# A change to a kernel

A Trainium2 kernel in raw Bass. Each change is traced through the code before it is run; then its result is given, and at the end why.

## The inputs

From the reference program:

~~~python
D_MODEL = 1024
BATCH = 1
SEQ = 1024
DEPTH = 1
DEC_BATCH = 1
DEC_SEQ = 512
PAST_LEN = 128
GRID_W = 64
N_BRANCH = 3
BRANCH_W = D_MODEL // 2
NA_HEAD_DIM = 64
NA_HEADS = BRANCH_W // NA_HEAD_DIM
NA_KH = 8
NA_KW = 16
NA_QC = 16
NA_KB = NA_QC + NA_KW
NA_NCB = GRID_W // NA_QC
DN_HEAD_DIM = 128
DN_HEADS = BRANCH_W // DN_HEAD_DIM
DN_CHUNK = 64
CONV_W = 4
LRU_WIDTH = BRANCH_W
LRU_BLOCKS = 8
LRU_BLOCK_W = LRU_WIDTH // LRU_BLOCKS
LRU_C = 8.0
D_FF = 4 * D_MODEL
SPLIT_SIZES = (3 * BRANCH_W, 3 * BRANCH_W, BRANCH_W, 2 * DN_HEADS, 2 * DN_HEADS, LRU_WIDTH, LRU_WIDTH, N_BRANCH * D_MODEL)
D_IN_PROJ = sum(SPLIT_SIZES)
NORM_EPS = 1e-6
kernel_name = "hybrid_na_gdn_rglru_encoder"
~~~

The reference program's inputs, by name, type and shape:

~~~text
x_prompt: float32 [1, 1024, 1024]
x_sample: float32 [1, 512, 1024]
norm1: float32 [1, 1024]
w_in: float32 [1, 1024, 7696]
na_rpb: float32 [1, 8, 15, 31]
dn_conv_w: float32 [1, 4, 1536]
dn_a_log: float32 [1, 2, 4]
dn_dt_bias: float32 [1, 2, 4]
dn_norm: float32 [1, 128]
lru_conv_w: float32 [1, 4, 512]
lru_conv_b: float32 [1, 512]
lru_w_r: float32 [1, 2, 8, 64, 64]
lru_b_r: float32 [1, 2, 512]
lru_w_i: float32 [1, 2, 8, 64, 64]
lru_b_i: float32 [1, 2, 512]
lru_lam: float32 [1, 2, 512]
w_br: float32 [1, 3, 512, 1024]
w_out: float32 [1, 1024, 1024]
norm2: float32 [1, 1024]
w_mlp1: float32 [1, 1024, 4096]
w_mlp2: float32 [1, 4096, 1024]
norm_f: float32 [1024]
~~~

## The kernel

This version passes the check below. Parts that the changes do not touch are left out, as marked.

~~~python
from contextlib import ExitStack
import concourse.bass as bass
import numpy as np
from concourse import mybir
F32 = mybir.dt.float32
F32R = mybir.dt.float32r
U8 = mybir.dt.uint8
ACT = mybir.ActivationFunctionType
ALU = mybir.AluOpType
AX = mybir.AxisListType
P = 128
D = 1024
KD = D // P
SEG = [(0, 1024), (1024, 512)]
# ... lines 15 to 28 left out
HEADS = 4
# ... lines 30 to 42 left out
class Space:
# ... lines 44 to 54 left out
    def over(self, first, second, shape, dt, other):
        with self.nc.sbuf_tensor(f"{self.name}_{first}", [P] + list(shape), dt) as t:
# ... lines 57 to 65 left out
def mm3(pe, out, w_hi, w_lo, x_hi, x_lo, first, last):
    pe.matmul(out, w_hi, x_hi, start=first, stop=False)
# ... lines 68 to 81 left out
class Chain:
    def __init__(self, eng, sem, i, per):
        self.eng, self.sem, self.i, self.per, self.n = eng, sem, i, per, 0
    def add(self, ins):
        ins.then_inc(self.sem, 1)
        self.n += 1
        return ins
    def link(self, ins):
        self.add(ins)
        self.wait()
    def wait(self):
        self.eng.wait_ge(self.sem, self.i * self.per + self.n)
    def end(self):
        assert self.n == self.per, self.n
def log1p_steps(dve, c, e, z, z2, acc):
    c.link(dve.tensor_scalar(z2, e, 2.0, None, ALU.add))
    c.link(dve.reciprocal(z, z2))
    c.link(dve.tensor_tensor(z, z, e, ALU.mult))
    c.link(dve.tensor_tensor(z2, z, z, ALU.mult))
    c.link(dve.tensor_scalar(acc, z2, 2.0 / 17, 2.0 / 15, ALU.mult, ALU.add))
    for n in (13, 11, 9, 7, 5, 3, 1):
        c.link(dve.tensor_tensor(acc, acc, z2, ALU.mult))
        c.link(dve.tensor_scalar(acc, acc, 2.0 / n, None, ALU.add))
    c.link(dve.tensor_tensor(acc, acc, z, ALU.mult))
# ... lines 106 to 146 left out
def conv_steps(dve, c, out, xpad, cw, bias=None):
    for j in range(CW):
        for o, (b, n) in zip((0, 1024 + 3), SEG):
# ... lines 150 to 152 left out
            elif j == 0:
# ... lines 154 to 157 left out
def front(nc, sources, gain, w, proj, o_t, conv_w, conv_b, w_r, b_r, w_i, b_i, lam, u_hi, u_lo, ident, ones, rpb, v_mid, near,
# ... lines 159 to 173 left out
    R = 2 * HEADS
# ... lines 175 to 177 left out
    DN_UNITS = [(i, n) for i in range(HEADS) for n in (1, 0, 2)]
# ... lines 179 to 194 left out
    with Space(nc, "pj") as s:
# ... lines 196 to 215 left out
        xq, yd, th, squares, roots = (s.sb(v, shape) for v, shape in (
            ("xq", [2, PADW]), ("yd", [NYB, T]), ("th", [T]), ("squares", [T]), ("roots", [NTB, TB])))
# ... lines 218 to 270 left out
        def _(sp):
# ... lines 272 to 370 left out
            for p in range(NSL + 1):
# ... lines 372 to 380 left out
                if c is not None:
# ... lines 382 to 387 left out
                    conv_load(sp, xq[:, c % 2], proj[TILE_DN + n * HEADS + i], xq_in[c % 2])
# ... lines 389 to 422 left out
        def _(pool):
            def low_square(g):
# ... lines 425 to 428 left out
                pool.tensor_tensor(sq_lo[:, g % 2], squares[:, tb * TB:(tb + 1) * TB], sq_hi[:, g % 2].bitcast(F32),
# ... lines 430 to 467 left out
        def _(act):
            def high_square(g):
# ... lines 470 to 473 left out
                act.copy(sq_hi[:, g % 2], squares[:, tb * TB:(tb + 1) * TB]).then_inc(dn_high, 1)
# ... lines 475 to 521 left out
            for p in range(1, NSL + 1):
# ... lines 523 to 591 left out
                if c is not None and DN_UNITS[c][1] < 2:
# ... lines 593 to 602 left out
                    act.activation(squares[:], yd[:, c % NYB], ACT.Square).then_inc(dn_square, 1)
# ... lines 604 to 682 left out
        def _(dve):
# ... lines 684 to 715 left out
            c = Chain(dve, chain, 0, 1 + 2 + LOG1P_STEPS + 4)
# ... lines 717 to 719 left out
            c.link(dve.tensor_scalar(lt[:, 0], lmf, -1.0, None, ALU.mult))
            c.link(dve.tensor_tensor(lt[:, 1], lt[:, 0], lmf, ALU.max))
# ... lines 722 to 724 left out
            c.link(dve.tensor_scalar(lt[:, 0], lt[:, 0], 0.0, None, ALU.max))
            c.link(dve.tensor_tensor(sp2[:], sp2[:], lt[:, 0], ALU.add))
# ... lines 727 to 730 left out
            c.end()
# ... lines 732 to 750 left out
            def decays():
                c = Chain(dve, dchain, 0, 7 + LOG1P_STEPS)
                dve.wait_ge(dprm_in, 32)
                dve.wait_ge(a_in, 16)
                c.link(dve.tensor_scalar(ar[r96, :], ar[r96, :], dt[r96, :], None, ALU.add))
                c.link(dve.scalar_tensor_tensor(t1[r96, :], ar[r96, :], -1.0, ar[r96, :], ALU.mult, ALU.max))
# ... lines 757 to 759 left out
                c.link(dve.scalar_tensor_tensor(t1[r96, :], ar[r96, :], 0.0, t1[r96, :], ALU.max, ALU.add))
                dve.wait_ge(decay_exp, 1)
                c.link(dve.tensor_scalar(t1[r96, :], t1[r96, :], ea[r96, :], -1.0, ALU.mult, ALU.mult))
# ... lines 763 to 765 left out
                c.link(dve.tensor_scalar(br[r96, :], br[r96, :], 1.0, 0.5, ALU.add, ALU.mult))
                dve.sem_inc(sums, 2)
                c.end()
            dve.wait_ge(zeroed, 3)
            for p in range(1, NSL + 1):
                if not is_gate[p - 1]:
# ... lines 772 to 782 left out
                    elif 2 * NH_PAIR <= tiles[p - 1] < 3 * NH_PAIR:
# ... lines 784 to 799 left out
                if i is not None:
# ... lines 801 to 803 left out
                    cc = Chain(dve, conv_chain, i, 2 * CW)
                    conv_steps(dve, cc, xc, xpad, cw[:, i], cb[:, i:i + 1])
                    dve.sem_inc(conv_done, 1)
                    cc.end()
# ... lines 808 to 813 left out
                if p == DECAY + 3:
                    dve.wait_ge(g_turned, 1)
                    for kind, (src, o) in enumerate(((0, 0), (1, HEADS), (2, 0), (2, HEADS))):
                        dve.tensor_copy(cols[:, :, kind, :], turned_g[:, src * C + o * NT:src * C + (o + HEADS) * NT]
                                        .rearrange("p (h t) -> p h t", h=HEADS))
# ... lines 819 to 824 left out
                if c is not None:
# ... lines 826 to 830 left out
                    dc = Chain(dve, dn_chain, c, 2 * CW)
                    conv_steps(dve, dc, yd[:, c % NYB], xq[:, c % 2], dcw[:, c])
                    dve.sem_inc(dn_conv, 1)
                    dc.end()
# ... lines 835 to 857 left out
def decay_columns(dve, c, cols, col, ncol, cx, gq, lnb, sb):
    c.link(dve.tensor_copy(col, cols))
# ... lines 860 to 868 left out
def decay_row(g_rows, h, d):
    return g_rows[bass.ds(h + d * (2 * HEADS + HEADS), 1), :].to_broadcast([P, T])
def attention(nc, proj, v_mid, bias_t, o_t, ident, masks, dn_y, g_rows, cols, ahead, oz):
# ... lines 872 to 888 left out
        return sum(group(x) is not None for x in range(u + 1))
# ... lines 890 to 894 left out
    with Space(nc, "na") as s:
# ... lines 896 to 982 left out
        def _(pe):
            def score(u):
# ... lines 985 to 989 left out
                elif j == 0 and g == 1:
# ... lines 991 to 1042 left out
        def _(dve):
            dve.tensor_scalar(lnb[:], cols[:, :, 2:4], 1e-30, None, ALU.max).then_inc(d_rates, 1)
            for u in range(U + 2):
# ... lines 1046 to 1076 left out
                if u == DCOL_AT:
                    dve.wait_ge(dg_in, 32)
                    dc = Chain(dve, d_chain, 0, 9)
# ... lines 1080 to 1082 left out
                    dc.end()
# ... lines 1084 to 1134 left out
    def keep(n, tile, pattern, base, step, fill=0.0):
# ... lines 1136 to 1151 left out
        keep(n + 2, blocks, [[-2 * m, P // (2 * m)], [0, m]], -d * m, 1)
        keep(n + 3, blocks, [[2 * m, P // (2 * m)], [0, m]], m - 1 + d * m, -1)
        pool.wait_ge(chain, n + 4)
        pool.tensor_copy(join[:, d], work[:]).then_inc(chain, 1)
        n += 5
    pool.wait_ge(chain, n)
DCHAINS = [(d, g) for g in range(len(SEG)) for d in range(2)]
STEPS = SEG[0][1] // P
BOTH = SEG[1][1] // P
NG6 = 2 * NTB
ORDER = (0, 3, 4, 5, 1, 2)
GRAMS = (2, 0, 1)
PREP = (4, 5, 0, 1, 3, 2)
NS = 3 * NG6
NTR = 2 * NG6
U_LAG, T_LAG = 2, 4
Q32 = tuple(slice(32 * q, 32 * q + 32) for q in range(4))
SUM_AT, SQUARES_AT, LENGTHS_AT, MEAN_AT, ROOT_AT, DIAG_AT = 0, 3, 4, 5, 7, 7
SPREAD_AT, NORM_AT, GATE_AT = (9, 11, 13), (10, 12, 14), 14
COLUMNS_AT, CEXP_AT = 1, 9
TURN_AT = (0, 3, 6, 9, 12, 15)
TOKEN_AT = ((0, 1), (3, 4), (6, 7), (9, 10), (12, 13), (15, 16))
INCL_AT = {8: 4, 10: 5, 12: 0, 14: 1}
STRICT_LAST = (4, 5, 0)
STRICT_MID = {0: 1, 1: 2}
STRICT_END = {0: 3}
INCL_END = {3: 3, 4: 2}
AMAT_IN = {0: (4, 5), 1: (0, 1), 2: (3, 2)}
QK_IN = {0: (4, 5), 1: (0, 1), 5: (3, 2)}
CUT_IN, WIDE_IN, ZTANH_IN, ZGATE_IN, SPREAD_IN = 2, 3, 4, 6, 7
EG_IN = (5, 6)
SOLVE = 2 + 2 * 14
FIRST_BRANCH = 2
EARLY = BW // P * NTB
def early_piece(early, q):
    qk2, am = early[0:2]
    b = qk2[:, 0] if q < EARLY // 2 else am[:]
    q = q % (EARLY // 2)
    return b.rearrange("p a b n -> p (a b n)")[:, q * TB:(q + 1) * TB]
def early_weights(early):
    return early[2][:, 0].rearrange("p d t -> p (d t)")[:, 2 * T - TB:2 * T]
def strided(buf, at, dims):
    a = buf[:]
    return bass.AP(tensor=a.tensor, offset=a.offset + at, ap=[a.ap[0]] + dims)
def deltanet(nc, proj, dn_y, g_rows, cols, masks, ahead, o_t, norm_w, ident, ones, oz, w_br):
    strict, incl, join = masks
    UN = [(tg, d) for tg in range(NTB) for d in range(2)]
    with Space(nc, "dn") as s:
        names = ("y_in0", "y_in1", "z_in", "g_in", "prm_in", "stored", "out_done", "chain",
                 "kt_mm", "kt_ev", "cols_in", "cexp", "eg", "qd", "gram", "mask_s", "mask_i", "exp_s", "exp_i", "am_done", "qk_done",
                 "cleared", "cut_a", "cut_d", "wide", "solve", "spread", "un0_d0", "un0_d1", "un0_late", "tn0_act", "tn0_pool",
                 "s_mm", "s_ev", "u_mm", "u_ev", "t_mm", "t_ev", "ks", "r", "new_mm", "new_ev", "o_mm", "o_ev", "st_mm", "st_ev",
                 "osum", "osq", "oss", "omean", "orr", "oroot", "odiag", "obc", "onorm", "zt", "gated", "s0", "blank", "seen", "early_in")
        S = {x: s.sem(x) for x in names}
        y2, gq, kb, col2, ncol2, cx2, lnb, sb2 = ahead
        with nc.sbuf_tensor("dn_th", [P, T], F32) as th:
            pass
        st = s.sb("st", [4, P])
        rb, nb = s.sb("rb", [4, P]), s.sb("nb", [4, P])
        dd0 = kb[:].rearrange("p (a j) n -> p a j n", j=4)
        kd, bv = (kb[:, 2 * NT * x:2 * NT * (x + 1)].rearrange("p (d t) n -> p d t n", d=2) for x in range(2))
        qk2 = s.sb("qk", [2, NG6, 4, P])
# ... lines 1214 to 1218 left out
        c1, c2, sol = s.sb("c1", [32, 32]), s.sb("c2", [32, 32]), s.sb("sol", [32, 32])
        part = s.sb("part", [2 * 56])
# ... lines 1221 to 1243 left out
        def o_bank(step, j):
            return j if step < BOTH else 2 + j
        def done(i, step, j):
            return i * 24 + K_OF[(step, j)] + 1
        def last_step(step, j):
            return step == SEG[DCHAINS[j][1]][1] // P - 1
        def read(i, step, j):
            return i * 20 + K_READ.index((step, j)) + 1
        def kept(i, step, j):
            return i * 20 + K_KEPT.index((step, j)) + 1
# ... lines 1254 to 1260 left out
        def _(sp):
# ... lines 1262 to 1276 left out
            def store(i):
                sp.wait_ge(S["out_done"], i + 1)
                sp.dma_start(flat(o_t[dsl(i + HEADS)].rearrange("a p n -> p a n")), oc[0]).then_inc(S["stored"], 16)
# ... lines 1280 to 1282 left out
            for i in range(HEADS - 1):
# ... lines 1284 to 1286 left out
                    store(i - 1)
                    load_z(i)
            kb = BW // P
            def load_early(q):
                tb, k = divmod(q, kb)
                sp.dma_start(early_piece(early, q), o_t[FIRST_BRANCH * kb + k, :, tb * TB:(tb + 1) * TB]).then_inc(S["early_in"], 16)
            sp.wait_ge(S["o_mm"], (HEADS - 1) * 24)
            sp.dma_start(early_weights(early).rearrange("p (k n) -> p k n", k=kb),
                         w_br.rearrange("b (k p) n -> p b k n", p=P)[:, FIRST_BRANCH, :, 0:P]).then_inc(S["early_in"], 16)
            for q in range(EARLY // 2):
                load_early(q)
            store(HEADS - 2)
            load_z(HEADS - 1)
            sp.wait_ge(S["s_mm"], NS * HEADS)
            for q in range(EARLY // 2, EARLY):
                load_early(q)
            sp.wait_ge(S["early_in"], 16 * (EARLY + 1))
            sp.wait_ge(S["prm_in"], 16)
            sp.wait_ge(S["stored"], 16 * HEADS)
        @block.gpsimd
        def _(pool):
            def masked(out, i, n, mask):
                tg, d = UN[n]
                return pool.tensor_tensor(out, four(gq[:, i % 2, d, tg * TB:(tg + 1) * TB]),
                                          mask[:, d].unsqueeze(1).to_broadcast([P, 4, P]), ALU.add)
            def decayed_queries(i):
                for d in range(2):
                    pool.wait_ge(S["eg"], i * 2 + d + 1)
                    if d == 0:
                        pool.wait_ge(S[f"y_in{i % 2}"], i // 2 * 48 + 48)
                    pool.tensor_tensor(gq[:, i % 2, d], gq[:, i % 2, d], y2[:, i % 2, 0], ALU.mult).then_inc(S["qd"], 1)
            def solve(i):
                c = Chain(pool, S["solve"], i, SOLVE)
                both = [528, 2]
                pool.wait_ge(S["wide"], i + 1)
                if i:
                    pool.wait_ge(S["spread"], 2 * i)
                squares = [both, [32, 16], [1, 16]]
                c.link(pool.tensor_copy(strided(sol, 0, squares), strided(c2, 0, squares)))
                c.link(pool.memset(strided(sol, 0, [both, [33, 16]]), 1.0))
                for j in range(1, 15):
                    n = 15 - j
                    term = strided(part, 0, [[j * n, 2], [n, j], [1, n]])
                    right = strided(sol, j + 1, [both, [32, j], [1, n]])
                    c.link(pool.tensor_tensor(term, strided(sol, j, [both, [32, j], [0, n]]),
                                              strided(c2, 33 * j + 1, [both, [0, j], [1, n]]), ALU.mult))
                    c.link(pool.tensor_tensor(right, right, term, ALU.add))
                c.end()
            def place(i):
                pool.wait_ge(S["spread"], 2 * i + 1)
                if i:
                    pool.wait_ge(S["t_ev"], i * NTR)
                    pool.wait_ge(S["u_mm"], i * NS)
                for q in Q32:
                    pool.tensor_copy(by_direction(tn, q, 1)[:, :, :, q], compact(c1, q, 1)).then_inc(S["tn0_pool"], 1)
                pool.wait_ge(S["tn0_pool"], 4 * i + 4)
            for buf in (c1, sol):
                pool.memset(flat(buf[:]), 0.0).then_inc(S["cleared"], 1)
            for buf in (un, tn):
                pool.memset(buf[:].rearrange("p a j n -> p (a j n)"), 0.0).then_inc(S["cleared"], 1)
            pool.wait_ge(S["cleared"], 4)
            pool.sem_inc(S["mask_s"], NG6)
            pool.sem_inc(S["mask_i"], NG6)
            solve(0)
            place(0)
            for i in range(HEADS):
                if i + 1 == HEADS:
                    decayed_queries(i)
                    continue
                pool.wait_ge(S["g_in"], (i + 1) * 32 + 32)
                if i:
                    pool.wait_ge(S["o_mm"], i * 24)
                for n in PREP:
                    masked(qk2[:, (i + 1) % 2, n], i + 1, n, incl).then_inc(S["mask_i"], 1)
                decayed_queries(i)
                for k, n in enumerate(ORDER):
                    pool.wait_ge(S["s_mm"], i * NS + 2 * NG6 + k + 1)
                    masked(am[:, n], i + 1, n, strict).then_inc(S["mask_s"], 1)
                solve(i + 1)
                place(i + 1)
        @block.scalar
        def _(act):
            def out_squares(h):
                act.wait_ge(S["osum"], h + 1)
                act.activation(th[:], oc[0], ACT.Square).then_inc(S["osq"], 1)
            def out_root(h):
                act.wait_ge(S["orr"], h + 1)
                act.activation(ors[:], orr[:], ACT.Sqrt).then_inc(S["oroot"], 1)
            def column_exp(i):
                act.wait_ge(S["cols_in"], i + 1)
                act.activation(flat(cx2[:, i % 2]), flat(cx2[:, i % 2]), ACT.Exp).then_inc(S["cexp"], 1)
            def exponentials(i, n, buf, bias, sign, done):
                tg, d = UN[n]
                act.wait_ge(S["cols_in"], i + 1)
                for j in range(4):
                    t = 4 * tg + j
                    last = act.activation(buf[:, j], buf[:, j], ACT.Exp, bias=bias[:, i % 2, d, t:t + 1], scale=sign)
                last.then_inc(done, 1)
            def strict_decays(i, n):
                act.wait_ge(S["mask_s"], i * NG6 + ORDER.index(n) + 1)
                exponentials(i, n, am[:, n], sb2, -1.0, S["exp_s"])
            def incl_decays(i, n):
                act.wait_ge(S["mask_i"], prepared(i, n))
                exponentials(i, n, qk2[:, i % 2, n], ncol2, 1.0, S["exp_i"])
            def row_decays(i, d):
                act.wait_ge(S["mask_s"], i * NG6 + NG6)
                act.wait_ge(S["mask_i"], i * NG6 + NG6)
                act.wait_ge(S["cols_in"], i + 1)
                act.activation(gq[:, i % 2, d], gq[:, i % 2, d], ACT.Exp).then_inc(S["eg"], 1)
            def cut_blocks(i):
# ... lines 1397 to 1400 left out
                else:
                    act.wait_ge(S["cleared"], 4)
                for q in Q32:
                    act.copy(compact(c1, q, 0), by_direction(am, q, 0)[:, :, :, q]).then_inc(S["cut_a"], 1)
            def place(i):
                act.wait_ge(S["spread"], 2 * i + 1)
                if i:
                    act.wait_ge(S["new_mm"], (i - 1) * 24 + 4 * BOTH)
                    act.wait_ge(S["u_mm"], i * NS)
                else:
                    act.wait_ge(S["cleared"], 4)
                for q in Q32:
                    act.copy(by_direction(un, q, 0)[:, 0:NTB:2, :, q], compact(c1, q, 0)[:, 0:NTB:2]).then_inc(S["un0_d0"], 1)
                act.wait_ge(S["spread"], 2 * i + 2)
                for q in Q32:
                    act.copy(by_direction(tn, q, 0)[:, :, :, q], compact(c2, q, 0)).then_inc(S["tn0_act"], 1)
            def main(i, more):
# ... lines 1418 to 1426 left out
                    if k < NG6:
                        last = act.copy(sbuf_s[k % 4], ps[:, k % 2])
                    else:
                        for x, y in parts(k // NG6, UN[ORDER[k % NG6]][1]):
                            last = act.copy(sbuf_s[k % 4][x, :, y], ps[x, k % 2, :, y])
                    last.then_inc(S["s_ev"], 1)
                    if T_LAG <= k < NTR + T_LAG:
                        turned(k - T_LAG)
                    if i and k == SQUARES_AT:
                        out_squares(i - 1)
                    if i and k == ROOT_AT:
                        out_root(i - 1)
                    if k == CEXP_AT and more:
                        column_exp(i + 1)
                    if k in INCL_AT and more:
                        incl_decays(i + 1, INCL_AT[k])
                act.wait_ge(S["stored"], i * 16 + 16)
                if more:
                    for n in STRICT_LAST:
                        strict_decays(i + 1, n)
                for step in range(STEPS):
                    for j, d, t in live_chains(step):
                        act.wait_ge(S["new_mm"], done(i, step, j))
                        act.copy(nb[:, j], ps[:, j, 1]).then_inc(S["new_ev"], 1)
                    if more and step in STRICT_MID:
                        strict_decays(i + 1, STRICT_MID[step])
                    if more and step == CUT_IN:
                        cut_blocks(i + 1)
                    for j, d, t in live_chains(step):
                        act.wait_ge(S["o_mm"], done(i, step, j))
                        if step < BOTH and not last_step(step, j):
                            act.wait_ge(S["st_ev"], kept(i, step, j))
                        act.copy(oc[d][:, t * P:(t + 1) * P], ps[:, o_bank(step, j), 3]).then_inc(S["o_ev"], 1)
                    if more:
                        if step in STRICT_END:
                            strict_decays(i + 1, STRICT_END[step])
                        if step in INCL_END:
                            incl_decays(i + 1, INCL_END[step])
                        if step in EG_IN:
                            row_decays(i + 1, EG_IN.index(step))
                    if step == ZTANH_IN:
                        act.wait_ge(S["z_in"], i * 16 + 16)
                        act.wait_ge(S["onorm"], NTB * i)
                        act.activation(work[:], zt, ACT.Tanh, scale=0.5).then_inc(S["zt"], 1)
                if more:
                    place(i + 1)
            act.sem_inc(S["cexp"], 1)
            act.sem_inc(S["exp_s"], NG6)
            act.sem_inc(S["exp_i"], NG6)
            for d in range(2):
                row_decays(0, d)
            cut_blocks(0)
            place(0)
            for i in range(HEADS - 1):
                main(i, True)
            main(HEADS - 1, False)
            act.wait_ge(S["o_ev"], HEADS * 24)
        @block.tensor
        def _(pe):
            def out_lengths(h):
                pe.wait_ge(S["osq"], h + 1)
                for t in range(NT):
# ... lines 1489 to 1514 left out
            def main(i, more):
                if i:
                    pe.wait_ge(S["st_ev"], i * 20)
                    pe.wait_ge(S["o_ev"], i * 24)
# ... lines 1519 to 1552 left out
                                                 stop=True, tile_position=(x.start, x.start))
                        last.then_inc(S["u_mm"], 1)
                        if k in TURN_AT:
                            token_major(i, TURN_AT.index(k))
                        if i and k == LENGTHS_AT:
                            out_lengths(i - 1)
                        if i and k in SPREAD_AT:
                            out_spread(i - 1, SPREAD_AT.index(k))
                    if T_LAG <= step < NTR + T_LAG:
                        k = step - T_LAG
                        n = ORDER[k % NG6]
                        pe.wait_ge(S["u_ev"], i * NS + k + 1)
                        if k >= 2:
                            pe.wait_ge(S["t_ev"], i * NTR + k - 1)
                        for j in range(4):
                            last = pe.transpose(ps[:, 4 + 2 * (k % 2), j], un[:, n, j], ident[:])
                        last.then_inc(S["t_mm"], 1)
                pe.wait_ge(S["s_ev"], i * NS + NS)
                pe.wait_ge(S["kt_ev"], i * 12 + 12)
                pe.wait_ge(S["t_ev"], i * NTR + NTR)
                if more:
                    pe.wait_ge(S["u_ev"], i * NS + NS - 1)
                    gram(i + 1, 0)
                pe.wait_ge(S["u_ev"], i * NS + NS)
                pe.wait_ge(S["s0"], i + 1)
                pe.wait_ge(S["qd"], i * 2 + 2)
                for step in range(STEPS):
                    live = live_chains(step)
                    if step:
                        for j, d, t in live:
                            pe.wait_ge(S["st_ev"], kept(i, step - 1, j))
                            if step <= BOTH:
                                pe.wait_ge(S["o_ev"], done(i, step - 1, j))
                            pe.matmul(ps[:, j, 0], y2[:, i % 2, 1, t * P:(t + 1) * P], st[:, j], start=True, stop=True).then_inc(S["ks"], 1)
                    for j, d, t in live:
                        if step:
                            pe.wait_ge(S["r"], read(i, step, j))
                        pe.matmul(ps[:, j, 1], un[:, 2 * (t // 4) + d, t % 4], rb[:, j] if step else bv[:, d, t],
                                  start=True, stop=True).then_inc(S["new_mm"], 1)
                    if more and step < 2:
                        gram(i + 1, 1 + step)
                    for j, d, t in live:
                        pe.wait_ge(S["new_ev"], done(i, step, j))
                        if not last_step(step, j):
                            pe.matmul(ps[:, j, 2], kd[:, d, t], nb[:, j], start=True, stop=True).then_inc(S["st_mm"], 1)
                        if step == BOTH:
                            pe.wait_ge(S["o_ev"], done(i, step - 1, 2 + j))
                        if step > BOTH:
                            pe.wait_ge(S["o_ev"], done(i, step - 1, j))
                        o = ps[:, o_bank(step, j), 3]
                        if step:
                            pe.matmul(o, st[:, j], gq[:, i % 2, d, t * P:(t + 1) * P], start=True, stop=False)
                        pe.matmul(o, nb[:, j], qk2[:, i % 2, 2 * (t // 4) + d, t % 4], start=step == 0, stop=True).then_inc(S["o_mm"], 1)
            for x in range(NTB):
                gram(0, x)
            for i in range(HEADS - 1):
                main(i, True)
            main(HEADS - 1, False)
        @block.vector
        def _(dve):
            def out_sum(h):
                dve.wait_ge(S["o_ev"], h * 24 + 24)
                dve.tensor_tensor(oc[0], oc[0], oc[1], ALU.add).then_inc(S["osum"], 1)
            def out_mean(h):
                dve.wait_ge(S["oss"], h + 1)
                dve.tensor_scalar(oms[:], ps[:, 3, 0, 0:NT], 1.0 / P, EPS, ALU.mult, ALU.add).then_inc(S["omean"], 1)
                dve.wait_ge(S["omean"], h + 1)
                dve.reciprocal(orr[:], oms[:]).then_inc(S["orr"], 1)
            def out_diag(h):
                dve.wait_ge(S["oroot"], h + 1)
                dve.tensor_tensor(diag, ident[:].unsqueeze(1).to_broadcast([P, NT, P]),
                                  ors[:].unsqueeze(2).to_broadcast([P, NT, P]), ALU.mult).then_inc(S["odiag"], 1)
            def out_norm(h, tb):
                dve.wait_ge(S["obc"], NTB * h + tb + 1)
                dve.scalar_tensor_tensor(three(oc[0])[:, tb], three(oc[0])[:, tb], nw[:], flat(ps[:, 3]),
                                         ALU.mult, ALU.mult).then_inc(S["onorm"], 1)
            def out_gate(h):
                dve.wait_ge(S["onorm"], NTB * h + NTB)
                dve.wait_ge(S["gated"], h + 1)
# ... lines 1632 to 1634 left out
                decay_columns(dve, c, cols[:, i], col2[:, i % 2], ncol2[:, i % 2], cx2[:, i % 2], gq[:, i % 2], lnb[:, i], sb2[:, i % 2])
                dve.sem_inc(S["cols_in"], 1)
            def scores(i, n):
                tg = UN[n][0]
                decays = am[:, n] if i else dd0[:, 2 * n]
                dve.wait_ge(S["gram"], i * NTB + GRAMS.index(tg) + 1)
                dve.wait_ge(S["exp_s"], prepared(i, n))
                dve.scalar_tensor_tensor(am[:, n], ps[:, 4 + 2 * (GRAMS.index(tg) % 2)], -1.0, decays, ALU.mult,
                                         ALU.mult).then_inc(S["am_done"], 1)
            def queries(i, n):
                tg = UN[n][0]
                decays = qk2[:, i % 2, n] if i else dd0[:, 2 * n + 1]
                dve.wait_ge(S["gram"], i * NTB + GRAMS.index(tg) + 1)
                dve.wait_ge(S["exp_i"], prepared(i, n))
                dve.tensor_tensor(qk2[:, i % 2, n], ps[:, 5 + 2 * (GRAMS.index(tg) % 2)], decays, ALU.mult).then_inc(S["qk_done"], 1)
            def cut_blocks(i):
                dve.wait_ge(S["am_done"], i * NG6 + NG6)
                if i:
                    dve.wait_ge(S["tn0_pool"], i * 4)
                    dve.wait_ge(S["un0_late"], i * 4)
                    dve.wait_ge(S["un0_d0"], i * 4)
                else:
                    dve.wait_ge(S["cleared"], 4)
                for q in Q32:
                    dve.transpose(compact(c1, q, 1), by_direction(am, q, 1)[:, :, :, q]).then_inc(S["cut_d"], 1)
            def widen(i):
                dve.wait_ge(S["cut_a"], i * 4 + 4)
                dve.wait_ge(S["cut_d"], i * 4 + 4)
                if i:
                    dve.wait_ge(S["tn0_act"], i * 4)
                dve.transpose(c2[:], c1[:].rearrange("p m c -> p c m")).then_inc(S["wide"], 1)
            def narrow(i):
                dve.wait_ge(S["solve"], (i + 1) * SOLVE)
                dve.wait_ge(S["wide"], i + 1)
                dve.transpose(c1[:].rearrange("p m a -> p a m"), sol[:].rearrange("p b a -> p a b")).then_inc(S["spread"], 1)
                dve.transpose(c2[:].rearrange("p m b -> p b m"), sol[:]).then_inc(S["spread"], 1)
                dve.wait_ge(S["spread"], 2 * i + 2)
            def place(i):
                for t, free in ((slice(1, NTB), 4 * BOTH), (slice(0, 1), 24)):
                    if i:
                        dve.wait_ge(S["new_mm"], (i - 1) * 24 + free)
                    else:
                        dve.wait_ge(S["cleared"], 4)
                    for q in Q32:
                        dve.tensor_copy(by_direction(un, q, 1)[:, t, :, q], compact(c2, q, 1)[:, t]).then_inc(S["un0_d1"], 1)
                for q in Q32:
                    dve.tensor_copy(by_direction(un, q, 0)[:, 1:2, :, q], compact(c1, q, 0)[:, 1:2]).then_inc(S["un0_late"], 1)
            def token_major(i, n, d):
                dve.wait_ge(S["kt_mm"], i * 6 + n + 1)
                tg = n // 2
                fac = (cx2, col2)[n % 2][:, i % 2, 2 + d, 4 * tg:4 * tg + 4]
                dve.tensor_tensor((kd, bv)[n % 2][:, d, 4 * tg:4 * tg + 4], ps[:, 2], fac.unsqueeze(2).to_broadcast([P, 4, P]),
                                  ALU.mult).then_inc(S["kt_ev"], 1)
            def prepare(i, part, c):
                if part == 0:
                    dve.wait_ge(S["cexp"], i + 1)
                    c.link(dve.scalar_tensor_tensor(cx2[:, i % 2, 0:2], col2[:, i % 2, 2:4], -1.0, cx2[:, i % 2, 0:2], ALU.mult, ALU.mult))
                if part == WIDE_IN:
                    widen(i)
                for n in AMAT_IN.get(part, ()):
                    scores(i, n)
                for n in QK_IN.get(part, ()):
                    queries(i, n)
                if part == SPREAD_IN:
                    narrow(i)
            def main(i, more, c, nxt):
                for k in range(NS):
                    level, n = k // NG6, ORDER[k % NG6]
                    d, bank = UN[n][1], 5 + 2 * (k % 2)
                    dve.wait_ge(S["u_mm"], i * NS + k + 1)
                    dve.sem_inc(S["seen"], 1)
                    if level == 0:
                        last = dve.copy_predicated(un[:, n], join[:, d].unsqueeze(1).to_broadcast([P, 4, P]), ps[:, bank])
                    else:
                        for x, y in parts(level, d):
                            last = dve.tensor_copy(un[x, n, :, y], ps[x, bank, :, y])
                    last.then_inc(S["u_ev"], 1)
                    for a in range(2 * NTB):
                        if k in TOKEN_AT[a]:
                            token_major(i, a, TOKEN_AT[a].index(k))
                    if i:
                        if k == SUM_AT:
                            out_sum(i - 1)
                        if k == MEAN_AT:
                            out_mean(i - 1)
                        if k == DIAG_AT:
                            out_diag(i - 1)
                        if k in NORM_AT:
                            out_norm(i - 1, NORM_AT.index(k))
                        if k == GATE_AT:
                            out_gate(i - 1)
                    if k == COLUMNS_AT and more:
                        columns(i + 1, nxt)
                dve.sem_inc(S["s0"], 1)
                for step in range(STEPS):
                    live = live_chains(step)
                    if step:
                        for j, d, t in live:
                            dve.wait_ge(S["ks"], read(i, step, j))
                            dve.wait_ge(S["new_mm"], done(i, step - 1, j))
                            dve.scalar_tensor_tensor(rb[:, j], ps[:, j, 0], cx2[:, i % 2, d, t:t + 1], bv[:, d, t], ALU.mult, ALU.add).then_inc(S["r"], 1)
                    if more:
                        prepare(i + 1, step, nxt)
                    if step == ZGATE_IN:
                        dve.wait_ge(S["zt"], i + 1)
                        dve.scalar_tensor_tensor(zt, work[:], 1.0, zt, ALU.add, ALU.mult).then_inc(S["gated"], 1)
                    for j, d, t in live:
                        if last_step(step, j):
                            continue
                        dve.wait_ge(S["st_mm"], kept(i, step, j))
                        dve.wait_ge(S["o_mm"], done(i, step, j))
                        if step:
                            dve.scalar_tensor_tensor(st[:, j], st[:, j], cx2[:, i % 2, EGL[d], t:t + 1], ps[:, j, 2], ALU.mult, ALU.add).then_inc(S["st_ev"], 1)
                        else:
                            dve.tensor_copy(st[:, j], ps[:, j, 2]).then_inc(S["st_ev"], 1)
                    if more and step == CUT_IN:
                        cut_blocks(i + 1)
                if more:
                    place(i + 1)
                c.end()
            dve.wait_ge(S["prm_in"], 16)
            chains = [Chain(dve, S["chain"], i, K_DN) for i in range(HEADS)]
            dve.memset(ps[:, 0:2], 0.0).then_inc(S["blank"], 1)
            dve.sem_inc(S["chain"], 9)
            chains[0].n = 9
            dve.sem_inc(S["cols_in"], 1)
            for part in range(STEPS):
                prepare(0, part, chains[0])
                if part == CUT_IN:
                    cut_blocks(0)
            place(0)
            for i in range(HEADS - 1):
                main(i, True, chains[i], chains[i + 1])
            main(HEADS - 1, False, chains[HEADS - 1], None)
            dve.wait_ge(S["gated"], HEADS)
    return early
K_OF = {}
K_READ, K_KEPT = [], []
for _step in range(8):
    for _j, (_d, _g) in enumerate(DCHAINS):
        if _step < SEG[_g][1] // P:
            K_OF[(_step, _j)] = len(K_OF)
            if _step:
                K_READ.append((_step, _j))
            if _step < SEG[_g][1] // P - 1:
                K_KEPT.append((_step, _j))
K_DN = 1 + 8 + 1
class MlpViews:
    def __init__(self, held, m_lo, gate, spare, stats):
        self.hi, self.lo = held, m_lo
        raw = gate[:].rearrange("p a n -> p (a n)")
        self.v_hi, self.v_lo = held[:, 0], m_lo[:, 0]
        self.w1_raw = raw[:, 0:2 * D].rearrange("p (k n) -> p k n", k=KD)
        self.w2_raw = raw[:, 2 * D:4 * D].rearrange("p (j n) -> p j n", j=2)
        self.xn, self.g2, self.gf = spare[:, 0:2 * D].rearrange("p (b n) -> p b n", b=2), spare[:, 2 * D:3 * D], spare[:, 3 * D:4 * D]
        self.ss, self.ms, self.rr, self.rstd = (stats[:, n] for n in range(4))
    def w1_hi(self, m):
        return self.hi[:, 1].rearrange("p k n -> p (k n)")[:, m % 4 * D:(m % 4 + 1) * D].rearrange("p (k n) -> p k n", k=KD)
    def w1_lo(self, m):
# ... lines 1794 to 1798 left out
def merge_project(nc, proj, o_t, w_br, w_out, x_tm, under_x, rows, oz, norm_w, ident, ones, shared, w1, w2, gain2, gainf, early):
# ... lines 1800 to 1808 left out
    with Space(nc, "mo") as s:
        held, m_lo, total, gate, stats = shared
        spare = oz[:].rearrange("p a n -> p (a n)")
        first = MlpViews(held, m_lo, gate, spare, stats)
# ... lines 1813 to 1823 left out
        last_sum, last_sq, last_len, last_mean, last_recip, last_root, last_diag, last_spread, last_norm, last_gated, last_out, nw_in = (
            s.sem(f"last_{x}") for x in ("sum", "sq", "len", "mean", "recip", "root", "diag", "spread", "norm", "gated", "out", "nw"))
        nw = s.sb("nw", [1])
        oms, orr, ors = (s.sb(x, [NT]) for x in ("oms", "orr", "ors"))
        oc, squares, zt = oz[:, 0], oz[:, 1], oz[:, 2]
# ... lines 1829 to 1877 left out
        def _(sp):
# ... lines 1879 to 1903 left out
            for sl in range(SLOTS):
# ... lines 1905 to 1917 left out
                elif sl == MS:
# ... lines 1919 to 1921 left out
                elif rd and sl - MS - KD < NT - TPB:
                    t = sl - MS - KD + TPB
                    sp.dma_start(x_tm[:, t], rows[t]).then_inc(x_in[t], 16)
                if (rd, c) == (1, 0):
                    for buf, v in ((first.g2, gain2), (first.gf, gainf)):
                        sp.dma_start(buf, v.rearrange("(a n) -> a n", a=1).to_broadcast([P, D])).then_inc(gain_in, 16)
                if (rd, c) == (2, 0):
                    sp.wait_ge(gated, MS)
                    sp.dma_start(first.w1_raw, w1_t[:, :, 0:2 * P]).then_inc(w1_in, 16)
                if rd == 2 and c in (2, 4):
                    j = c // 2 - 1
                    sp.dma_start(first.w2_raw[:, j], w2[j * P:(j + 1) * P, :]).then_inc(w2_in[j], 16)
                if (rd, c) == (5, 0):
                    sp.wait_ge(w1_lo_done, 2)
                    sp.dma_start(first.w1_raw, w1_t[:, :, 2 * P:4 * P]).then_inc(w1_in, 16)
# ... lines 1937 to 1941 left out
        def _(act):
# ... lines 1943 to 1962 left out
            for sl in range(SLOTS):
# ... lines 1964 to 1966 left out
                if sl == 0:
                    act.wait_ge(last_sum, 1)
                    act.activation(squares, oc, ACT.Square).then_inc(last_sq, 1)
# ... lines 1970 to 1977 left out
                elif sl == MS:
                    high_m(KD - 1)
                at_slot = (rd, c)
                if at_slot in SQUARE_AT:
# ... lines 1982 to 1987 left out
                    act.activation(first.xn[:, j % 2], x_tm[:, j], ACT.Square, accum_out=first.ss[:, j:j + 1]).then_inc(squared, 1)
                if at_slot == ROOT_AT:
                    act.wait_ge(recip, 1)
                    act.activation(first.rstd[:, 0:TPB], first.rr[:, 0:TPB], ACT.Sqrt).then_inc(rooted, 1)
                if at_slot in HIGH_V_AT:
                    j = HIGH_V_AT[at_slot]
                    act.wait_ge(turned, j + 1)
                    act.copy(first.v_hi[:, :, j * P:(j + 1) * P], turn_bank(j)).then_inc(v_hi_done, 1)
                if at_slot in HIGH_W1_AT:
# ... lines 1997 to 1999 left out
                    act.copy(first.w1_hi(m), first.w1_raw[:, :, m % 2 * P:(m % 2 + 1) * P]).then_inc(w1_hi_done, 1)
# ... lines 2001 to 2018 left out
        def _(pe):
            for sl in range(SLOTS):
# ... lines 2021 to 2023 left out
                if br is not None:
# ... lines 2025 to 2037 left out
                    if sl == 1:
                        pe.wait_ge(last_sq, 1)
                        for t in range(NT):
                            last = pe.matmul(ps[:, 6, t:t + 1], squares[:, t * P:(t + 1) * P], ones[:, 0:1], start=True, stop=True)
# ... lines 2042 to 2051 left out
                for t in range(TPB):
# ... lines 2053 to 2061 left out
                    elif t == TPB - 1:
                        last.then_inc(slot_done, 1)
                if (rd, c) in TURN_AT_SLOT:
# ... lines 2065 to 2068 left out
                    for k in range(KD):
                        last = pe.transpose(turn_bank(j)[:, k], first.xn[:, j % 2, k * P:(k + 1) * P], ident[:])
                    last.then_inc(turned, 1)
        @block.vector
        def _(dve):
# ... lines 2074 to 2117 left out
            def normal(j):
                if j >= 2:
                    dve.wait_ge(turned, j - 1)
                dve.scalar_tensor_tensor(first.xn[:, j % 2], x_tm[:, j], first.rstd[:, j:j + 1], first.g2, ALU.mult, ALU.mult).then_inc(normed, 1)
            def low_v(j):
                dve.wait_ge(v_hi_done, j + 1)
                sl = slice(j * P, (j + 1) * P)
                dve.tensor_tensor(first.v_lo[:, :, sl], turn_bank(j), first.v_hi[:, :, sl].bitcast(F32), ALU.subtract).then_inc(v_lo_done, 1)
            def low_w1(m):
                dve.wait_ge(w1_hi_done, m + 1)
                dve.tensor_tensor(first.w1_lo(m), first.w1_raw[:, :, m % 2 * P:(m % 2 + 1) * P], first.w1_hi(m).bitcast(F32),
                                  ALU.subtract).then_inc(w1_lo_done, 1)
            for rd in range(RND):
# ... lines 2131 to 2137 left out
                if rd == 1:
                    dve.wait_ge(gain_in, 32)
                    dve.wait_ge(squared, TPB)
                    dve.tensor_scalar(first.ms[:, 0:TPB], first.ss[:, 0:TPB], 1.0 / D, EPS, ALU.mult, ALU.add).then_inc(meaned, 1)
                    dve.wait_ge(meaned, 1)
                    dve.reciprocal(first.rr[:, 0:TPB], first.ms[:, 0:TPB]).then_inc(recip, 1)
# ... lines 2144 to 2437 left out
def trunk(nc, outs, x_prompt, x_sample, norm1, w_in, na_rpb, dn_conv_w, dn_a_log, dn_dt_bias, dn_norm, lru_conv_w,
          lru_conv_b, lru_w_r, lru_b_r, lru_w_i, lru_b_i, lru_lam, w_br, w_out, norm2, w_mlp1, w_mlp2, norm_f):
    with ExitStack() as whole:
# ... lines 2441 to 2447 left out
        dn_y = scratch("dn_y", (HEADS, 3, P, T))
        g_rows = scratch("g_rows", (4 * HEADS, T))
# ... lines 2450 to 2453 left out
        cols = whole.enter_context(nc.sbuf_tensor("cols", [P, HEADS, 4, NT], F32))
# ... lines 2455 to 2460 left out
        oz = whole.enter_context(nc.sbuf_tensor("oz", [P, 3, T], F32))
        with ExitStack() as held:
# ... lines 2463 to 2465 left out
            ahead = [held.enter_context(nc.sbuf_tensor(f"dn_{name}", [P] + shape, F32)) for name, shape in (
                ("yn", [2, 3, T]), ("gq", [2, 2, T]), ("kb", [4 * NT, P]), ("col", [2, 4, NT]), ("ncol", [2, 4, NT]), ("cx", [2, 6, NT]), ("lnb", [HEADS, 2, NT]), ("sb", [2, 2, NT]))]
# ... lines 2468 to 2471 left out
        with ExitStack() as held_all:
            x_tm = held_all.enter_context(nc.sbuf_tensor("x_tm", [P, NT, D], F32))
            held = held_all.enter_context(nc.sbuf_tensor("held", [P, NTB, KD, TB], F32R))
            with nc.sbuf_tensor("m_lo", [P, NTB, KD, TB], F32R) as m_lo:
                pass
            total = held_all.enter_context(nc.sbuf_tensor("total", [P, NTB, KD, TB], F32))
            gate = held_all.enter_context(nc.sbuf_tensor("gate", [P, 3, T], F32))
            stats = held_all.enter_context(nc.sbuf_tensor("stats", [P, 4, TB // 4], F32))
# ... lines 2480 to 2504 left out
~~~

## The check

Each version is built for the chip and then run in the instruction-level simulator with its race detector on. The run must end, and the outputs must be finite and agree with the reference within bounds. A version can fail by a data race, a semaphore race, a deadlock, NaN or inf, wrong values, a read of memory that it has not written, or a refusal by the build. The simulator fills memory that was never written with NaN and refuses most reads of bytes that still belong to an earlier tile. The race detector takes semaphore waits and drains, with what follows from them, as order. Queue order serves between TensorE's matmuls and transposes, except in the row-tile case below; on another engine it does not order a compute instruction's write after an earlier compute instruction's read, whatever the distance. It also counts as data races, when nothing orders them, two engines on one PSUM bank and 32-partition quadrant, reads included; two matmuls from different row tiles of one tiling mode into one bank and quadrant; and two Pool instructions in which different Q7 cores both read or both write the same 16 partitions, the cores being counted from each operand's start partition. A wait on an engine's compute instruction covers its earlier compute instructions. Most reads of SBUF or PSUM bytes last written under another tensor's name are refused, padding included.

## Change 1, to the kernel above

~~~diff
--- before.py
+++ after.py
@@ -1454,8 +1454,6 @@
                         cut_blocks(i + 1)
                     for j, d, t in live_chains(step):
                         act.wait_ge(S["o_mm"], done(i, step, j))
-                        if step < BOTH and not last_step(step, j):
-                            act.wait_ge(S["st_ev"], kept(i, step, j))
                         act.copy(oc[d][:, t * P:(t + 1) * P], ps[:, o_bank(step, j), 3]).then_inc(S["o_ev"], 1)
                     if more:
                         if step in STRICT_END:
@@ -1581,8 +1579,6 @@
                     if step:
                         for j, d, t in live:
                             pe.wait_ge(S["st_ev"], kept(i, step - 1, j))
-                            if step <= BOTH:
-                                pe.wait_ge(S["o_ev"], done(i, step - 1, j))
                             pe.matmul(ps[:, j, 0], y2[:, i % 2, 1, t * P:(t + 1) * P], st[:, j], start=True, stop=True).then_inc(S["ks"], 1)
                     for j, d, t in live:
                         if step:
@@ -1597,7 +1593,7 @@
                             pe.matmul(ps[:, j, 2], kd[:, d, t], nb[:, j], start=True, stop=True).then_inc(S["st_mm"], 1)
                         if step == BOTH:
                             pe.wait_ge(S["o_ev"], done(i, step - 1, 2 + j))
-                        if step > BOTH:
+                        elif step:
                             pe.wait_ge(S["o_ev"], done(i, step - 1, j))
                         o = ps[:, o_bank(step, j), 3]
                         if step:
~~~

### Trace

1. Hunks in order.
 - ACT `main`, oc copies: drops the `S["st_ev"]` wait at `kept(i, step, j)` for `step < BOTH`. Touches `ps[:, o_bank(step, j), 3]` and `oc`.
 - PE `main`, ks matmuls: drops the `S["o_ev"]` wait at `done(i, step - 1, j)` for 1 <= step <= BOTH. Touches `ps[:, j, 0]`.
 - PE `main`, o matmuls: `if step > BOTH` becomes `elif step`, so the `o_ev` wait now also serves steps 1 to 3. Touches `ps[:, o_bank(step, j), 3]`.

2. Geometry. `flat(ps[:, 3])` meets a TB-wide operand and `ps[:, j, 0]` is a 128-column matmul output, so the second index of `ps` is the bank and the third one of four 512-byte pieces. The allocation line is left out, but these uses fit 4 * 128 * 4 = 2048 bytes. `BOTH` = 512 // 128 = 4 and `STEPS` = 8. `o_bank` gives bank j for steps 0 to 3 and 2 + j for steps 4 to 7. Chains 0 and 1 run 8 steps; chains 2 and 3 run 4.

3. Counts. `K_OF` has 4 * 4 + 4 * 2 = 24 entries: `done(0,0,0)` = 1, `done(0,1,0)` = 5, `done(0,3,2)` = 15, `done(0,7,1)` = 24. `K_KEPT` has 12 + 2 + 6 = 20, matching `i * 20`. `K_READ` has 12 + 8 = 20. No increment changed, so no total moves.

4. Third hunk: is piece 3 overwritten before ACT has read it? At step 1, j = 0, PE waits `o_ev >= done(0,0,0)` = 1 before writing `ps[:, 0, 3]`. At step 3, j = 2, it waits for `done(0,2,2)` = 11. At step 4, j = 0, the output is bank 2 and the kept branch waits for `done(0,3,2)` = 15. At step 7, j = 1, it waits for `done(0,6,1)` = 22. The bytes of piece 3 are protected on all steps; this closes for piece 3 only.

5. Could the moved wait form a cycle? The ACT copy for step 0 needs `o_mm` from step 0 only. DVE's `r` at step 1 needs `ks` and `new_mm` from PE, both issued before the moved wait. ACT's `nb` copies at step 1 follow its step 0 oc copies in program order and need nothing from the later o matmul. No cycle arises; only earlier events are awaited.

6. First hunk: what orders ACT's read of piece 3 against DVE's read of piece 2 in the same bank? At i = 0, step 0, j = 0, ACT runs `act.wait_ge(S["o_mm"], done(i, step, j))` with value 1, then reads `ps[:, 0, 3]`. DVE waits `st_mm >= 1` and `o_mm >= 1`, then runs `dve.tensor_copy(st[:, j], ps[:, j, 2])`, reading bank 0. Both are released by the same `o_mm` increment. DVE never waits on `o_ev` here, and ACT no longer waits on `st_ev`.

7. Could an indirect path order them? Between, DVE runs `prepare(1, 0, nxt)`, waiting on `cexp`, `gram`, `exp_s` and `exp_i`. The ACT work for part 0 precedes its step loop: column 9 for `cexp`, `STRICT_LAST` for n = 4 and 5, `INCL_AT` for n = 4 and 5. None follows the oc copy. At i = 3, `more` is False and `prepare` disappears altogether. In the other direction, ACT's waits before the copy are `new_mm`, `stored` and `o_mm`; none follows DVE's `st` copy. The pair stays unordered. The Trainium skill's PSUM page says that two different engines in one bank and quadrant at once collide, two reads included and disjoint columns included. The check counts this as a data race.

8. Same place on a middle trip: step 2, j = 1 has ACT reading `ps[:, 1, 3]` after `o_mm >= 10`, and DVE's `scalar_tensor_tensor` reading `ps[:, 1, 2]` after the same value. Unordered again. On step 5, ACT reads bank 2 for j = 0 while DVE reads bank 0, so the late steps are clear of this pair. On step 3, j = 2, `last_step` skips the DVE read.

9. Second hunk: does `st_ev` alone keep PE out of ACT's bank? At step 1, j = 0, PE waits `st_ev >= kept(0,0,0)` = 1 and writes `ps[:, 0, 0]`. That is a second unordered pair, TensorE write against ScalarE read in bank 0. At step 4, PE writes bank 0 while the step 3 oc copy from bank 0 may be pending; the later `done(0,3,2)` wait does not precede that ks matmul.

10. Values: every consumer still has its data semaphore, so no dependency on bytes is lost. The faults are bank conflicts. The ACT/DVE read pair of step 6 comes first, at i = 0, step 0, released by one increment and ordered by nothing on any schedule. The PE/ACT pair of step 9 follows at step 1. The forecast is a data race reported on PSUM bank 0, before any deadlock or wrong value.

Verdict before the run: it fails with a data race (chance of passing: 3 in 100).

### Result

The version failed with a data race.

~~~text
PsumBankConflict: PSUM bank conflict (core 0): Activation READ(dn_ps) and the earlier DVE READ(dn_ps) both use PSUM bank 0, partitions 0-31, and nothing orders them: the earlier instruction is DVE instruction #930 and engine Activation is only synchronized with DVE instructions through #924.
Prior Instruction I-14744 : DVE TensorCopy wait:S[dn_o_mm]>=1 out=[dt.float32@dn_st_set:[[512, 128], [1, 128]]] in=[dt.float32@dn_ps_set+256:[[4096, 128], [1, 128]]]  update:S[dn_st_ev]++1
Current Instruction I-10953 : ACT TensorCopy wait:S[dn_o_mm]>=1 out=[dt.float32@oz_set:[[4608, 128], [1, 128]]] in=[dt.float32@dn_ps_set+384:[[4096, 128], [1, 128]]]  update:S[dn_o_ev]++1
~~~

## Why change 1 failed

Another version passed the same check. Against the failing version (the hunks that bear on the fault; 7 others are left out):

~~~diff
--- before.py
+++ after.py
@@ -1454,6 +1436,8 @@
                         cut_blocks(i + 1)
                     for j, d, t in live_chains(step):
                         act.wait_ge(S["o_mm"], done(i, step, j))
+                        if step < BOTH and not last_step(step, j):
+                            act.wait_ge(S["st_ev"], kept(i, step, j))
                         act.copy(oc[d][:, t * P:(t + 1) * P], ps[:, o_bank(step, j), 3]).then_inc(S["o_ev"], 1)
                     if more:
                         if step in STRICT_END:
@@ -1579,6 +1563,8 @@
                     if step:
                         for j, d, t in live:
                             pe.wait_ge(S["st_ev"], kept(i, step - 1, j))
+                            if step <= BOTH:
+                                pe.wait_ge(S["o_ev"], done(i, step - 1, j))
                             pe.matmul(ps[:, j, 0], y2[:, i % 2, 1, t * P:(t + 1) * P], st[:, j], start=True, stop=True).then_inc(S["ks"], 1)
                     for j, d, t in live:
                         if step:
@@ -1593,7 +1579,7 @@
                             pe.matmul(ps[:, j, 2], kd[:, d, t], nb[:, j], start=True, stop=True).then_inc(S["st_mm"], 1)
                         if step == BOTH:
                             pe.wait_ge(S["o_ev"], done(i, step - 1, 2 + j))
-                        elif step:
+                        if step > BOTH:
                             pe.wait_ge(S["o_ev"], done(i, step - 1, j))
                         o = ps[:, o_bank(step, j), 3]
                         if step:
~~~

In ACT `main`, the change removed `act.wait_ge(S["st_ev"], kept(i, step, j))`. At head 0, step 0, chain 0, both engines are then released by `o_mm` reaching 1. DVE copies `ps[:, 0, 2]` into `st` and ACT copies `ps[:, 0, 3]` into `oc`. The message shows this pair: offsets +256 and +384 with a partition row of 4096 elements, so both lie inside the first 512-element bank. ACT is synchronized with DVE only through #924, while the copy is #930. DVE never waits on `o_ev` here, so nothing orders them in the other direction either.

The rule that two engines may not share a bank and quadrant unordered, reads included, is stated by the check and by the message, and the Trainium skill's PSUM page measures it on trn2.

The first printed hunk restores the `st_ev` wait, which puts the ACT read after the DVE read: a cure for the reported pair. The second restores the `o_ev` wait before the ks matmul, which removes the second exposure, TensorE writing the bank that ACT may still read. The third returns the later wait to `step > BOTH`.

A chip would likely be harmed. The same PSUM page reports that ScalarE and VectorE reads overlapping in one bank and quadrant raise `PSUM_COLLISION` and mostly return wrong data. That this pair overlaps in time on a chip is not run.

The trace in hindsight. The forecast was right, by the true cause. Step 6 decided it, and step 7 ruled out indirect order.

Step 7 is false in "ACT's waits before the copy are `new_mm`, `stored` and `o_mm`". With `more` true, the `STRICT_LAST` calls and `STRICT_MID[0]` also make ACT wait on `mask_s` and `cols_in`. At head 0 the DVE increment for `cols_in` comes at `COLUMNS_AT` = 1, before the step loop, and Pool raises `mask_s` after waits, the last on `s_mm`, that are all met by work from before the step loop, so neither covers the `st` copy and the conclusion stands.

The recounted values 1, 5, 11, 15, 22, 24 and the totals 24 and 20 hold. Step 2 inferred the bank layout with the allocation left out; the printed offsets settle it.

The second fault in step 9 follows from the code but was not reported. The passing version does not have it, since its second printed hunk restores the wait before the ks matmul.

To carry over. When a wait is removed between two engines that touch different pieces of one PSUM bank, check order by bank and quadrant, even for two reads. When a wait is moved past a matmul, check every bank that the skipped matmul writes, not only the bytes the wait seems to guard.
